# A change to a kernel

A Trainium2 kernel in raw Bass. Each change is traced through the code before it is run; then its result is given, and at the end why.

## The inputs

From the reference program:

~~~python
D_MODEL = 2048
BATCH = 1
SEQ = 256
DEPTH = 2
N_MEM = 256
MEM_HEADS = 4
MEM_HEAD_DIM = 128
MEM_WIDTH = MEM_HEADS * MEM_HEAD_DIM
MIX_WIDTH = D_MODEL
TOKEN_WIDTH = MIX_WIDTH - MEM_WIDTH
POOL_GROUPS = 4
POOL_WINDOWS = (2, 4, 8, 16)
POOL_GROUP_DIM = TOKEN_WIDTH // POOL_GROUPS
MLA_HEADS = 12
QK_NOPE_DIM = 128
QK_ROPE_DIM = 64
V_HEAD_DIM = 128
Q_LORA_RANK = 512
KV_LORA_RANK = 512
ROPE_THETA = 10000.0
Q_BLOCK = 128
MLA_SCALE = (QK_NOPE_DIM + QK_ROPE_DIM) ** -0.5
MLA_IN_WIDTH = Q_LORA_RANK + KV_LORA_RANK + QK_ROPE_DIM + MEM_WIDTH
MLA_OUT_WIDTH = MLA_HEADS * V_HEAD_DIM + MEM_WIDTH
D_FF = 5632
CONV_WIDTH = 3
N_POOL_LAYERS = (DEPTH + 1) // 2
N_MLA_LAYERS = DEPTH // 2
ALPHA = (2 * DEPTH) ** 0.25
BETA = (8 * DEPTH) ** -0.25
LN_EPS = 1e-5
RMS_EPS = 1e-6
kernel_name = "hybrid_pool_mla_memory_encoder"
~~~

The reference program's inputs, by name, type and shape:

~~~text
x: float32 [1, 256, 2048]
mem: float32 [1, 256, 2048]
positions: int32 [1, 256]
pool_w_in: float32 [1, 2048, 2048]
pool_group_w: float32 [1, 4, 384, 384]
pool_scale: float32 [1, 1536]
pool_w_out: float32 [1, 2048, 2048]
mla_w_in: float32 [1, 2048, 1600]
mla_q_norm_g: float32 [1, 512]
mla_kv_norm_g: float32 [1, 512]
mla_w_uq: float32 [1, 512, 2304]
mla_w_uk: float32 [1, 512, 1536]
mla_w_uv: float32 [1, 512, 1536]
mla_w_out: float32 [1, 2048, 2048]
mem_w_kv: float32 [2, 2048, 1024]
ln1_g: float32 [2, 2048]
ln1_b: float32 [2, 2048]
ln2_g: float32 [2, 2048]
ln2_b: float32 [2, 2048]
ffn_w_up: float32 [2, 2048, 11264]
ffn_conv_w: float32 [2, 3, 11264]
ffn_conv_b: float32 [2, 11264]
ffn_w_down: float32 [2, 5632, 2048]
~~~

## The kernel

This version passes the check below. Parts that the changes do not touch are left out, as marked.

~~~python
from contextlib import ExitStack
import concourse.bass as bass
from concourse import mybir
P = 128
F32 = mybir.dt.float32
F32R = mybir.dt.float32r
I32 = mybir.dt.int32
ALU = mybir.AluOpType
ACT = mybir.ActivationFunctionType
AX_X = mybir.AxisListType.X
RING = 4
UNIT = 1024
BANK = 512
HEAD = 128
ROPE = 64
WINDOWS = (2, 4, 8, 16)
PAD = 8
MAGIC = 1.5 * 2.0 ** 23
TWO_PI_PARTS = (6.28125, 1.9350051879882812e-03, 3.0199159819e-07)
class Steps:
    def __init__(self, engine, sem):
        self.engine, self.sem, self.n, self.turn = engine, sem, 0, 0
    def done(self, instruction):
        instruction.then_inc(self.sem, 1)
        self.n += 1
        return self.n
    def wait(self, n=None):
        self.engine.wait_ge(self.sem, (self.n if n is None else n) + self.turn)
    def loop(self, i, per_turn):
        self.first, self.per_turn = self.n, per_turn
        self.turn = i * per_turn
    def end_loop(self, turns):
        assert self.n - self.first == self.per_turn, (self.n - self.first, self.per_turn)
        self.turn = 0
        self.n = self.first + self.per_turn * turns
def encoder_trunk(nc, x, mem, positions, pool_w_in, pool_group_w, pool_scale, pool_w_out, mla_w_in,
                  mla_q_norm_g, mla_kv_norm_g, mla_w_uq, mla_w_uk, mla_w_uv, mla_w_out, mem_w_kv,
                  ln1_g, ln1_b, ln2_g, ln2_b, ffn_w_up, ffn_conv_w, ffn_conv_b, ffn_w_down, inv_freq, out):
    _, S, D = x.shape
    DEPTH = ffn_w_up.shape[0]
    FF = ffn_w_down.shape[1]
    KC = D // P
    FC = FF // P
    TB = S // P
    MEM_HEADS = mem_w_kv.shape[2] // (2 * HEAD)
    MLA_HEADS = mla_w_uk.shape[2] // HEAD
    QL = mla_w_uq.shape[1]
    LC = QL // P
    POOL_CH = D - MEM_HEADS * HEAD
    POOL_CHUNKS = POOL_CH // P
    GC = POOL_CHUNKS // len(WINDOWS)
    ALPHA = (2 * DEPTH) ** 0.25
    MEM_SCALE = HEAD ** -0.5
    MLA_SCALE = (HEAD + ROPE) ** -0.5
    assert (S, D, DEPTH, FC, MEM_HEADS, MLA_HEADS, LC) == (256, 2048, 2, 44, 4, 12, 4)
    UG = KC // 2
    DG = FC // 2
    FG = FC // 4
    U_IN0 = 2 * UG
    U_K = [0, U_IN0 + 4 * UG]
    U_GW = U_K[1] + UG
    U_OUT = [U_GW + 6, 0]
    U_V = [UG, U_OUT[0] + 4 * UG]
    U_UP = [U_V[1] + UG, 0]
    U_DOWN = [U_UP[0] + 2 * FG * UG, 0]
    U_IN1 = U_DOWN[0] + 4 * DG
    U_UQ = U_IN1 + 3 * UG + 2
    U_QR = U_UQ + 6
    U_UK = U_QR + 3
    U_UV = U_UK + 6
# ... lines 71 to 73 left out
    U_END = U_DOWN[1] + 4 * DG
    G_IN0, G_GW, G_OUT0 = 2, 7, 10
    G_K, G_V = [0, 6], [1, G_OUT0 + 4]
# ... lines 77 to 79 left out
    G_UQ = G_IN1 + 4
    G_QR = G_UQ + 3
    G_UK = G_QR + 2
    G_UV = G_UK + 3
    G_OUT1 = G_UV + 3
    G_OUT = [G_OUT0, G_OUT1]
    G_UP = [G_UP0, G_OUT1 + 4]
    G_DOWN = [G_DOWN0, G_OUT1 + 4 + 2 * FG]
    H_K, H_IN0 = [0, 5], 1
    H_GW = H_K[1] + 1
    H_OUT = [H_GW + 3, 0]
    H_UP = [H_OUT[0] + 3, 0]
    H_DOWN = [H_UP[0] + 2 * FG, 0]
    H_IN1 = H_DOWN[0] + 3
    H_UQ = H_IN1 + 4
    H_QR = H_UQ + 3
    H_UK = H_QR + 2
# ... lines 97 to 99 left out
    kv_scratch = nc.dram_tensor("kv_scratch", (P, 8 * S), F32, kind="Internal").ap()
    with ExitStack() as ctx:
        def sb(name, shape, dt=F32):
            return ctx.enter_context(nc.sbuf_tensor(name, shape, dt))
        def sem(name):
            return ctx.enter_context(nc.semaphore(name))
# ... lines 106 to 109 left out
        KB = 1024
# ... lines 111 to 114 left out
        XY = base0
        AR = XY + KC * 2 * S * 4
        TR = AR + FC * 2 * S * 4
        assert nc.sbuf_base == TR + 3088 * 4, (nc.sbuf_base, TR)
        def at(name, shape, offset, dt=F32):
            return nc.alloc_sbuf_tensor_at(name, shape, dt, offset=offset)
        xy = at("xy", [P, KC, 2 * S], XY, F32R)
        act_hl = at("act_hl", [P, FC, 2 * S], AR, F32R)
        first_half = [at(f"first_half{k}", [P, 4, S], o) for k, o in ((0, AR + 32 * KB), (1, XY), (2, AR), (3, XY))]
        squares = [at(f"squares{k}", [P, 4, S], o + 4 * KB) for k, o in ((0, AR + 32 * KB), (1, XY), (2, AR), (3, XY))]
        sum_d = [at(f"sum_d{k}", [P, 4, S], o + 8 * KB) for k, o in ((0, AR + 32 * KB), (1, XY), (2, AR), (3, XY))]
        sum_dd = [at(f"sum_dd{k}", [P, 4, S], o + 12 * KB) for k, o in ((0, AR + 32 * KB), (1, XY), (2, AR), (3, XY))]
        mem_hl = at("mem_hl", [P, KC, 2 * S], AR, F32R)
        mem_rows = at("mem_rows", [P, TB, D], AR + 32 * KB)
        kv_mem = [at(f"kv_mem{l}", [P, 2, 4 * S], o) for l, o in ((0, AR + 49 * KB), (1, AR + 57 * KB))]
        x_rows = at("x_rows", [P, TB, D], AR + 65 * KB)
        conv_rows = at("conv_rows", [FC * 2, DEPTH, 4, P], AR + 81 * KB)
        ln_rows = at("ln_rows", [P, P], AR + 85 * KB)
        misc_rows = at("misc_rows", [POOL_CHUNKS + 2 * LC, P], AR + 85 * KB + 512)
        pos_i = at("pos_i", [P, S], AR + 86 * KB, I32)
        angle = at("angle", [P, S], AR + 87 * KB)
        turns = at("turns", [P, S], TR + 8 * KB)
        q_mem = [at("q_mem0", [P, 4, S], AR + 32 * KB + 13056), at("q_mem1", [P, 4, S], AR + 74 * KB)]
        u_pad = at("u_pad", [P, POOL_CHUNKS, S + 2 * PAD], AR + 32 * KB)
        win = [at(f"win{k}", [P, GC, S + 2 * PAD], TR + KB + 3264 * k) for k in range(2)]
        y_pool = [at(f"y_pool{k}", [P, 4, S], AR + (32 + 4 * k) * KB) for k in range(2)]
        pooled = at("pooled", [P, POOL_CHUNKS, 2 * S], AR + 65 * KB, F32R)
# ... lines 142 to 145 left out
        k_rope = at("k_rope", [P, 1, S], AR + 24 * KB)
        k_swap = at("k_swap", [P, 1, S], AR + 25 * KB)
        q_rope = at("q_rope", [P, MLA_HEADS // 2, S], AR + 26 * KB)
        q_swap = at("q_swap", [P, MLA_HEADS // 2, S], AR + 32 * KB)
        q_nope = at("q_nope", [P, MLA_HEADS, S], AR + 38 * KB)
        k_nope = at("k_nope", [P, MLA_HEADS, S], AR + 50 * KB)
        v_mla = at("v_mla", [P, TB, MLA_HEADS * HEAD], AR + 62 * KB)
        kv_back = at("kv_back", [P, 2, 4 * S], AR + 78 * KB)
        out_rows = at("out_rows", [P, TB, D], AR)
        h_pad = at("h_pad", [P, 4, S + 2], TR)
        gate = at("gate", [P, 4, S], TR + 4128)
        val = at("val", [P, 4, S], TR + 4128 + 4 * KB)
        probs = [at(f"probs{k}", [P, TB, S], TR + KB + 2 * KB * k) for k in range(3)]
        probs_t = [at(f"probs_t{k}", [P, TB, S], TR + 7 * KB + 2 * KB * k) for k in range(2)]
        soft = at("soft", [P, 4, 2 * 16], TR + 11 * KB)
        shift, mean, var, std, rstd, mean_sq, fold_a = [at(n, [P, S], TR + KB * k) for k, n in enumerate(
            ["shift", "mean", "var", "std", "rstd", "mean_sq", "fold_a"])]
        fold_b = at("fold_b", [P, 2, S], TR + 7 * KB)
        conv_col = sb("conv_col", [P, DEPTH, 4, 2 * FC])
        ln_col = sb("ln_col", [P, 4, DEPTH, KC])
        misc_col = sb("misc_col", [P, POOL_CHUNKS + 2 * LC])
        ident = sb("ident", [P, P])
        ones = sb("ones", [P, P])
        cos_t = sb("cos_t", [P, 1, S])
        sin_t = sb("sin_t", [P, 1, S])
        sign = sb("sign", [P, 1])
# ... lines 172 to 176 left out
        ps = ctx.enter_context(nc.psum_tensor("ps", [P, 8, BANK], F32))
# ... lines 178 to 208 left out
        neg_max = sem("neg_max")
# ... lines 210 to 251 left out
        pool_step = sem("pool_step")
        block = ctx.enter_context(nc.Block())
        def bank_set(g):
            return (g % 2) * 4
        def first_cols(g, nb=4):
            return ps[:, bank_set(g):bank_set(g) + nb, 0:S]
        def second_cols(g, nb=4):
            return ps[:, bank_set(g):bank_set(g) + nb, S:2 * S]
        def stat_banks(k):
            b = bank_set(LN_AT[k][4]) + 2
            return b, b + 1
        def head_bank(l, kind, n):
            n = {"scores": n % 3, "turned": 3 + n % 3, "out": 6 + n % 2}[kind]
            return (n + 4 * (1 - l)) % 8
        def wide(t, n):
            return t.to_broadcast([P, n, S])
        LN_AT = [(0, 0, U_OUT[0], UG, G_OUT[0], H_OUT[0]), (0, 1, U_DOWN[0], DG, G_DOWN[0], H_DOWN[0]),
                 (1, 0, U_OUT[1], UG, G_OUT[1], H_OUT[1]), (1, 1, U_DOWN[1], DG, G_DOWN[1], H_DOWN[1])]
        OUT_TURN = POOL_CHUNKS // 2
        SINGLES = 4
        PIECES = [(c, 1) for c in range(SINGLES)] + [(c, 2) for c in range(SINGLES, KC, 2)]
        NP = len(PIECES)
        EARLY = 3
        U_NEXT = [U_V[1], U_IN1, U_UP[1], U_END]
        def pieces_in(j):
            return sum(c <= 2 * j + 1 for c, _ in PIECES)
        def splits_after(k, p):
            if k == 0:
                return min(U_NEXT[0] + RING + 2 + p, U_UP[0] + RING + 2)
            first_left = RING if p > 1 else RING - 1
            return U_NEXT[k] + max(first_left, min(PIECES[p][0] // 2, RING + 2 if k != 1 else KC))
        HEADS = [[("mem", h) for h in range(MEM_HEADS)],
                 [("mem", h) for h in range(MEM_HEADS)] + [("mla", h) for h in range(MLA_HEADS)]]
        HEAD0 = [0, MEM_HEADS]
        def y_chunk(l, n):
            kind, h = HEADS[l][n]
            return POOL_CHUNKS + h if kind == "mem" else h
        def n_loads(u):
            if U_QR <= u < U_QR + 3:
                return LC
            return 2 if U_GW <= u < U_GW + 6 or U_IN1 + 2 * UG <= u < U_IN1 + 2 * UG + 2 or U_UQ <= u < U_QR else 1
        def landed(u):
            return 16 * sum(n_loads(v) for v in range(u % RING, u + 1, RING))
        @block.sync
        def _(sp):
            def load(u, src, turn=0):
                s = u % RING
                if u >= RING:
                    sp.wait_ge(lo_ready, u - RING + 1 + turn)
                sp.dma_start(raw[:, s, :].rearrange("p (a b) -> p a b", a=2), src).then_inc(raw_landed[s], 16)
            def load_parts(u, parts):
                s = u % RING
                assert len(parts) == n_loads(u)
                sp.wait_ge(lo_ready, u - RING + 1)
                for cols, n, src in parts:
                    if cols is None:
                        dst = raw[:, s, :].rearrange("p (c w) -> p c w", c=8)[:, :, n * ROPE:(n + 1) * ROPE]
                    else:
                        dst = raw[:, s, cols].rearrange("p (a b) -> p a b", a=n)
                    sp.dma_start(dst, src).then_inc(raw_landed[s], 16)
            def rows(w):
                return w.rearrange("(c p) n -> p c n", p=P)
            def load_groups(u0, w, cols, n_units, first=0):
                for g, c in enumerate(cols):
                    for j in range(n_units):
                        r = 2 * ((j + first) % n_units)
                        load(u0 + g * n_units + j, rows(w)[:, r:r + 2, c:c + 512])
            def load_group_loop(u0, w, n_groups, n_units):
                with sp.Fori(0, n_groups // 2) as i:
                    for g in range(2):
                        for j in range(n_units):
                            load(u0 + g * n_units + j,
                                 rows(w)[:, 2 * j:2 * j + 2,
                                         bass.ds(i * 1024 + g * 512, 512)],
                                 i * (2 * n_units))
# ... lines 327 to 358 left out
            def load_ffn(l):
                with sp.Fori(0, FG) as i:
                    for h in range(2):
                        for j in range(UG):
                            load(U_UP[l] + h * UG + j,
                                 rows(ffn_w_up[l])[:, 2 * j:2 * j + 2, bass.ds(i * 512 + h * FF, 512)], i * (2 * UG))
                load_group_loop(U_DOWN[l], ffn_w_down[l], 4, DG)
# ... lines 366 to 410 left out
            def skip(n):
                state[0] = n
            return to, skip
        @block.scalar
        def _(act):
            step = Steps(act, act_step)
            def split(u, turn, turn16):
                s = u % RING
                act.wait_ge(raw_landed[s], landed(u) + turn16)
                if u >= RING:
                    act.wait_ge(units_done, u - RING + 1 + turn)
                act.activation(w_hi[:, s, :], raw[:, s, :], ACT.Copy).then_inc(hi_ready, 1)
            split_to, skip_to = walk(act, split)
            def half_out(e, g, dst, nb=4):
                split_to(e + RING)
                act.wait_ge(units_done, e)
                act.activation(dst, first_cols(g, nb), ACT.Copy).then_inc(halves, 1)
# ... lines 428 to 436 left out
            def memory_keys(l):
                half_out(U_K[l] + UG, G_K[l], kv_mem[l][:, 0, :].rearrange("p (a b) -> p a b", a=4))
# ... lines 439 to 443 left out
                act.activation(res[:, 2 * j:2 * j + 2, :], bank, ACT.Copy)
                act.activation(xy[:, 2 * j:2 * j + 2, 0:S], bank, ACT.Copy).then_inc(x_hi, 1)
            def attention(l):
                heads, h0 = HEADS[l], HEAD0[l]
                n = len(heads)
                for s in range(n + 3):
                    if s < n:
                        scale = MEM_SCALE if heads[s][0] == "mem" else MLA_SCALE
                        act.wait_ge(neg_max, h0 + s + 1)
                        if s >= 3:
                            act.wait_ge(probs_turned, h0 + s - 2)
                        for t in range(TB):
                            ins = act.activation(probs[s % 3][:, t, :], ps[:, head_bank(l, "scores", s), t * S:(t + 1) * S], ACT.Exp,
                                                 bias=soft[:, 1, 2 * s + t:2 * s + t + 1], scale=scale,
                                                 accum_out=soft[:, 2, 2 * s + t:2 * s + t + 1])
                        ins.then_inc(exps, 1)
                    if 2 <= s < n + 2:
                        h = s - 2
                        act.wait_ge(probs_turned, h0 + h + 1)
                        if h >= 2:
                            act.wait_ge(heads_out, h0 + h - 1)
                        act.activation(probs_t[h % 2][:].rearrange("p a b -> p (a b)"),
                                       ps[:, head_bank(l, "turned", h), :], ACT.Copy).then_inc(probs_t_ready, 1)
                    if s >= 3:
                        h = s - 3
                        act.wait_ge(heads_out, h0 + h + 1)
                        act.activation(xy[:, y_chunk(l, h), 0:S], ps[:, head_bank(l, "out", h), 0:S],
                                       ACT.Copy).then_inc(y_hi, 1)
            def layer_norm(k):
                l, which, u0, n_units, g0, _ = LN_AT[k]
                for g in range(3):
                    if g:
                        act.wait_ge(evacuated, g0 + g)
                    if g == 1:
                        split_to(u0 + 2 * n_units + 1)
                        act.wait_ge(stat_done, 3 * k + 1)
                        act.activation(shift[:], ps[:, stat_banks(k)[0], 0:S], ACT.Copy, scale=1.0 / 512) \
                            .then_inc(shift_ready, 1)
                    half_out(u0 + (g + 1) * n_units, g0 + g, first_half[k][:])
                    if g == 1:
                        for gg, dst in ((0, sum_dd[k]), (1, squares[k])):
                            split_to(u0 + 2 * n_units + RING + gg + 1)
                            act.wait_ge(shifted, 4 * k + gg + 1)
                            act.activation(dst[:], res[:, 4 * gg:4 * gg + 4, :], ACT.Square).then_inc(squared, 1)
                    if g == 2:
                        act.wait_ge(sq_used, 2 * k + 1)
                        act.wait_ge(evacuated, g0 + 3)
                        act.activation(squares[k][:], res[:, 8:12, :], ACT.Square).then_inc(squared, 1)
                step.wait()
                step.done(act.activation(sqrt_warm[:], eps[:], ACT.Sqrt))
                split_to(u0 + 4 * n_units + RING - 1)
                act.wait_ge(sq_used, 2 * k + 2)
                for h in range(2):
                    act.wait_ge(shifted, 4 * k + 3 + h)
                    act.activation(squares[k][:, 2 * h:2 * h + 2, :], res[:, 12 + 2 * h:14 + 2 * h, :],
                                   ACT.Square).then_inc(squared, 1)
                if k == 0:
                    split_to(U_NEXT[0] + RING + 1)
                act.wait_ge(var_ready, k + 1)
                act.activation(std[:], var[:], ACT.Sqrt, bias=eps[:, 0:1]).then_inc(std_ready, 1)
                if k == 0:
                    split_to(U_NEXT[0] + RING + 2)
                gain, bias = ln_col[:, 2 * which, l, :], ln_col[:, 2 * which + 1, l, :]
                def add_bias(p):
                    c = PIECES[p][0]
                    if k < 3:
                        act.wait_ge(x_ready, KC // 2 + NP * k + p + 1)
                    act.activation(res[:, c, :], res[:, c, :], ACT.Identity, bias=bias[:, c:c + 1]).then_inc(affine, 1)
                for p, (c0, n) in enumerate(PIECES):
                    if p == SINGLES and k < 3:
                        add_bias(p - 1)
                    act.wait_ge(normed, NP * k + p + 1)
                    if n == 2:
                        for c in range(c0, c0 + n):
                            ins = act.activation(res[:, c, :], res[:, c, :], ACT.Identity, scale=gain[:, c:c + 1],
                                                 bias=bias[:, c:c + 1])
                        ins.then_inc(affine, 1)
                        if k < 3:
                            act.wait_ge(affine, NP * k + p + 1)
                            act.activation(xy[:, c0:c0 + n, 0:S], res[:, c0:c0 + n, :], ACT.Copy).then_inc(x_hi, 1)
                    elif k == 3:
                        add_bias(p)
                    else:
                        act.activation(xy[:, c0, 0:S], res[:, c0, :], ACT.Identity, bias=bias[:, c0:c0 + 1]) \
                            .then_inc(x_hi, 1)
                        if p:
                            add_bias(p - 1)
                    split_to(splits_after(k, p))
            def ffn(l):
                u0 = U_UP[l]
                A = RING + 2
# ... lines 535 to 538 left out
                    def ahead(a, b):
                        for j in range(a, b):
                            split(u0 + j, i * (2 * UG), i * (2 * UG // RING * 16))
# ... lines 542 to 550 left out
                    ahead(2 * UG + RING, 2 * UG + A)
                    act.wait_ge(product, i + (FG * l + 1))
                    act.wait_ge(kv_saved, 16)
                    act.activation(act_hl[:, bass.ds(i * 4, 4), 0:S], val[:], ACT.Copy).then_inc(act_hi, 1)
                skip_to(u0 + A + 2 * FG * UG)
            half_out(U_IN0 + UG, G_IN0, q_mem[0][:])
            act.wait_ge(pads_ready, 1)
            for g in range(3):
                half_out(U_IN0 + (2 + g) * UG, G_IN0 + 1 + g, u_pad[:, 4 * g:4 * g + 4, PAD:PAD + S])
            for k in range(len(WINDOWS)):
                if k == 3:
                    memory_keys(1)
                split_to(min(U_K[1] + RING + 3 * k, U_GW + RING))
                act.wait_ge(pool_diff, k + 1)
                act.activation(pooled[:, GC * k:GC * k + GC, 0:S], u_pad[:, GC * k:GC * k + GC, PAD:PAD + S],
                               ACT.Copy).then_inc(pool_hi, 1)
            attention(0)
            for g in range(3):
                split_to(U_GW + 2 * (g + 1) + RING)
                act.wait_ge(units_done, U_GW + 2 * (g + 1))
                if g == 2:
                    act.wait_ge(pool_y_ready, 1)
                for b in range(4):
                    ins = act.activation(y_pool[g % 2][:, b, :], ps[:, bank_set(G_GW + g) + b, 0:S], ACT.Copy,
                                         scale=misc_col[:, 4 * g + b:4 * g + b + 1])
                ins.then_inc(halves, 1)
                act.wait_ge(evacuated, G_GW + g + 1)
                act.activation(xy[:, 4 * g:4 * g + 4, 0:S], y_pool[g % 2][:], ACT.Copy).then_inc(pool_y_hi, 1)
            layer_norm(0)
            act.wait_ge(evacuated, G_V[1] + 1)
            act.dma_start(kv_scratch, kv_mem[1][:].rearrange("p a b -> p (a b)")).then_inc(kv_saved, 16)
            ffn(0)
            layer_norm(1)
            def latent_norm(n, e, g, gains):
                if n:
                    act.wait_ge(latent_ready, n)
                half_out(e, g, latent[:])
                act.wait_ge(evacuated, g + 1)
                act.activation(latent_sq[:], latent[:], ACT.Square).then_inc(lat_sq, 1)
# ... lines 590 to 599 left out
            def swap_halves(g, src, dst, quarters=range(4)):
                act.wait_ge(evacuated, g + 1)
                for q in quarters:
                    r, w = 32 * (q ^ 1), 32 * q
                    ins = act.activation(dst[w:w + 32, :, :], src[r:r + 32, :, :], ACT.Copy)
                ins.then_inc(swapped, 1)
# ... lines 606 to 619 left out
            split_to(U_OUT[1] + RING)
            attention(1)
            layer_norm(2)
            ffn(1)
# ... lines 624 to 629 left out
        def _(dve):
            step = Steps(dve, dve_step)
            def split(u, turn, turn16):
                s = u % RING
                dve.wait_ge(hi_ready, u + 1 + turn)
                dve.tensor_tensor(w_lo[:, s, :], raw[:, s, :], w_hi[:, s, :], ALU.subtract).then_inc(lo_ready, 1)
            split_to, skip_to = walk(dve, split)
            def add_half(e, g, h, dst, nb=4):
                split_to(e + RING)
                dve.wait_ge(halves, h + 1)
                dve.tensor_tensor(dst, dst, second_cols(g, nb), ALU.add).then_inc(evacuated, 1)
            def rows_out(e, g, dst):
                split_to(e + RING)
                dve.wait_ge(units_done, e)
                b = bank_set(g)
                dve.tensor_copy(dst, ps[:, b:b + TB, :]).then_inc(evacuated, 1)
            for j in range(KC // 2):
                dve.wait_ge(mem_hi, j + 1)
# ... lines 648 to 672 left out
            def heads_of(t):
                return t.rearrange("p (a b) -> p a b", a=4)
            def memory_keys(l):
                add_half(U_K[l] + UG, G_K[l], H_K[l], heads_of(kv_mem[l][:, 0, :]))
            def memory_values(l):
                rows_out(U_V[l] + UG, G_V[l], kv_mem[l][:, 1, :].rearrange("p (a b) -> p a b", a=TB))
            memory_keys(0)
            memory_values(0)
            def x_lo(c, n, src):
                dve.tensor_tensor(xy[:, c:c + n, S:2 * S], src, xy[:, c:c + n, 0:S], ALU.subtract).then_inc(x_ready, 1)
# ... lines 683 to 692 left out
            def attention(l):
                heads, h0 = HEADS[l], HEAD0[l]
                n = len(heads)
                for s in range(n + 3):
                    if s < n:
                        scale = MEM_SCALE if heads[s][0] == "mem" else MLA_SCALE
                        c = slice(2 * s, 2 * s + TB)
                        dve.wait_ge(scores_ready, h0 + s + 1)
                        scores = ps[:, head_bank(l, "scores", s), :].rearrange("p (a b) -> p a b", a=TB)
                        step.done(dve.tensor_reduce(soft[:, 0, c], scores, AX_X, ALU.max))
                        step.wait()
                        dve.tensor_scalar(soft[:, 1, c], soft[:, 0, c], -scale, None, ALU.mult).then_inc(neg_max, 1)
                    if 1 <= s <= n:
                        c = slice(2 * (s - 1), 2 * (s - 1) + TB)
                        dve.wait_ge(exps, h0 + s)
                        step.done(dve.reciprocal(soft[:, 3, c], soft[:, 2, c]))
                        step.wait()
                        for t in range(TB):
                            i = 2 * (s - 1) + t
                            ins = dve.tensor_scalar(probs[(s - 1) % 3][:, t, :], probs[(s - 1) % 3][:, t, :],
                                                    soft[:, 3, i:i + 1], None, ALU.mult)
                        ins.then_inc(probs_ready, 1)
                    if s >= 3:
                        h = s - 3
                        dve.wait_ge(y_hi, h0 + h + 1)
                        y = xy[:, y_chunk(l, h), :]
                        dve.tensor_tensor(y[:, S:2 * S], ps[:, head_bank(l, "out", h), 0:S], y[:, 0:S], ALU.subtract) \
                            .then_inc(y_ready, 1)
            def layer_norm(k):
                l, which, u0, n_units, g0, h0 = LN_AT[k]
                def chunks(g):
                    return res[:, 4 * g:4 * g + 4, :]
# ... lines 725 to 823 left out
            def ffn(l):
                u0 = U_UP[l]
                A = RING + 2
# ... lines 827 to 829 left out
                def convolve(dst, chunk, between=lambda: None):
                    def col(t, b):
                        return conv_col[:, l, t, bass.ds(chunk + b, 1)]
                    done = [step.done(dve.tensor_scalar(dst[:, b, :], h_pad[:, b, 1:S + 1], col(1, b), col(3, b),
                                                        ALU.mult, ALU.add)) for b in range(4)]
                    for t in (0, 2):
                        between()
                        for b in range(4):
                            step.wait(done[b])
                            done[b] = step.done(dve.scalar_tensor_tensor(
                                out=dst[:, b, :], in0=h_pad[:, b, t:t + S], scalar=col(t, b), in1=dst[:, b, :],
                                op0=ALU.mult, op1=ALU.add))
# ... lines 842 to 844 left out
                    def ahead(n):
                        for j in range(at_[0], n):
                            split(u0 + j, i * (2 * UG), 0)
                        at_[0] = n
                    def hidden(half):
                        g = G_UP[l] + half
                        dve.wait_ge(halves, i * 2 + (H_UP[l] + half + 1))
                        dve.tensor_tensor(h_pad[:, :, 1:S + 1], h_pad[:, :, 1:S + 1], second_cols(g), ALU.add) \
                            .then_inc(evacuated, 1)
                        dve.wait_ge(evacuated, i * 2 + (g + 1))
# ... lines 855 to 865 left out
                    dve.tensor_tensor(val[:], val[:], gate[:], ALU.mult).then_inc(product, 1)
                    dve.wait_ge(act_hi, i + (FG * l + 1))
                    a = act_hl[:, bass.ds(i * 4, 4), :]
                    dve.tensor_tensor(a[:, :, S:2 * S], val[:], a[:, :, 0:S], ALU.subtract).then_inc(act_ready, 1)
                step.end_loop(FG)
                skip_to(u0 + A + 2 * FG * UG)
            add_half(U_IN0 + UG, G_IN0, H_IN0, q_mem[0][:])
            for g in range(3):
                add_half(U_IN0 + (2 + g) * UG, G_IN0 + 1 + g, H_IN0 + 1 + g, u_pad[:, 4 * g:4 * g + 4, PAD:PAD + S])
            for k in range(len(WINDOWS)):
                if k == 3:
                    memory_keys(1)
                split_to(min(U_K[1] + RING + 3 * k, U_GW + RING))
                u = u_pad[:, GC * k:GC * k + GC, PAD:PAD + S]
                dve.wait_ge(windowed, k + 1)
                dve.tensor_tensor(u, win[(k + 1) % 2][:, :, PAD:PAD + S], u, ALU.subtract).then_inc(pool_diff, 1)
                dve.wait_ge(pool_hi, k + 1)
                p = pooled[:, GC * k:GC * k + GC, :]
                dve.tensor_tensor(p[:, :, S:2 * S], u, p[:, :, 0:S], ALU.subtract).then_inc(pooled_ready, 1)
            attention(0)
            for g in range(3):
                split_to(U_GW + 2 * (g + 1) + RING)
                dve.wait_ge(halves, H_GW + g + 1)
                yp = y_pool[g % 2]
                for b in range(4):
                    ins = dve.scalar_tensor_tensor(out=yp[:, b, :], in0=ps[:, bank_set(G_GW + g) + b, S:2 * S],
                                                   scalar=misc_col[:, 4 * g + b:4 * g + b + 1], in1=yp[:, b, :],
                                                   op0=ALU.mult, op1=ALU.add)
                ins.then_inc(evacuated, 1)
                dve.wait_ge(pool_y_hi, g + 1)
                y = xy[:, 4 * g:4 * g + 4, :]
                dve.tensor_tensor(y[:, :, S:2 * S], yp[:], y[:, :, 0:S], ALU.subtract).then_inc(pool_y_ready, 1)
            layer_norm(0)
            memory_values(1)
            ffn(0)
            layer_norm(1)
            def latent_norm(n, e, g, h):
                add_half(e, g, h, latent[:])
                dve.wait_ge(lat_sq, n + 1)
                sq = latent_sq
                step.done(dve.tensor_tensor(sq[:, 0:2, :], sq[:, 0:2, :], sq[:, 2:4, :], ALU.add))
                step.wait()
# ... lines 908 to 921 left out
            def rotate(n, t, swap, width):
                dve.wait_ge(swapped, (1, 3)[n - 1])
                step.done(dve.tensor_tensor(t[:], t[:], cos_t[:].to_broadcast([P, width, S]), ALU.mult))
                step.done(dve.tensor_tensor(swap[:], swap[:], sin_t[:].to_broadcast([P, width, S]), ALU.mult))
                step.wait()
                dve.tensor_tensor(t[:], t[:], swap[:], ALU.add).then_inc(rope_ready, 1)
# ... lines 928 to 943 left out
            split_to(U_OUT[1] + RING)
            attention(1)
            layer_norm(2)
            ffn(1)
            layer_norm(3)
        @block.gpsimd
        def _(pool):
            step = Steps(pool, pool_step)
            step.done(pool.memset(ident[:], 0.0))
            step.wait()
            step.done(pool.affine_select(out=ident[:], in_=ident[:], compare_op=ALU.not_equal, fill=1.0, base=0,
                                         pattern=[[-1, P]], channel_multiplier=1))
            step.wait()
# ... lines 957 to 998 left out
        def _(pe):
            def multiply(u, g, rhs, chunks, nb=4, width=512, first=False, last=False, turn=0, narrow=False):
                s, b0 = u % RING, bank_set(g)
                pe.wait_ge(lo_ready, u + 1 + turn)
                for c in range(chunks):
                    x_hl = rhs(c)
                    end = last and c == chunks - 1
                    for b in range(nb):
# ... lines 1007 to 1009 left out
                        if narrow:
                            pe.matmul(bank[:, 0:S], hi, x_hl[:, 0:S], start=first and c == 0, stop=False)
                            pe.matmul(bank[:, 0:S], hi, x_hl[:, S:2 * S], start=False, stop=False)
                            ins = pe.matmul(bank[:, 0:S], lo, x_hl[:, 0:S], start=False, stop=end)
# ... lines 1014 to 1016 left out
                        else:
                            pe.matmul(bank, hi, x_hl, start=first and c == 0, stop=False)
                            ins = pe.matmul(bank[:, S:2 * S], lo, x_hl[:, 0:S], start=False, stop=False)
                ins.then_inc(units_done, 1)
            def multiply_rows(u, g, lhs, chunks, first=False, last=False):
                s, b0 = u % RING, bank_set(g)
                pe.wait_ge(lo_ready, u + 1)
                for c in range(chunks):
                    x_hl = lhs(c)
                    hi, lo = w_hi[:, s, c * 512:(c + 1) * 512], w_lo[:, s, c * 512:(c + 1) * 512]
                    for t in range(TB):
                        x_hi_, x_lo_ = x_hl[:, t * P:(t + 1) * P], x_hl[:, S + t * P:S + (t + 1) * P]
                        end = last and c == chunks - 1
                        pe.matmul(ps[:, b0 + t, :], x_hi_, hi, start=first and c == 0, stop=False)
                        pe.matmul(ps[:, b0 + t, :], x_lo_, hi, start=False, stop=False)
                        ins = pe.matmul(ps[:, b0 + t, :], x_hi_, lo, start=False, stop=end)
                ins.then_inc(units_done, 1)
            def banks_free(g, turn=0):
                pe.wait_ge(evacuated, g - 1 + turn)
            def xy_chunk(j):
                return lambda c: xy[:, 2 * j + c, :]
            def column_sums(bank, src):
                return pe.matmul(ps[:, bank, 0:S], ones[:], src, start=True, stop=True)
            pe.wait_ge(consts_ready, 1)
            for j in range(KC // 2):
                pe.wait_ge(mem_landed[j // 2], 16)
                for c in range(2):
                    for t in range(TB):
                        ins = pe.transpose(ps[:, j, c * S + t * P:c * S + (t + 1) * P],
                                           mem_rows[:, t, (2 * j + c) * P:(2 * j + c + 1) * P], ident[:])
                ins.then_inc(mem_turned, 1)
            def memory_group(u, g, kind):
                for j in range(UG):
                    pe.wait_ge(mem_ready, j + 1)
                    (multiply, multiply_rows)[kind](u + j, g, lambda c: mem_hl[:, 2 * j + c, :], 2,
                                                    first=j == 0, last=j == UG - 1)
            for kind in range(2):
                pe.wait_ge(mem_ready, 4 * (kind + 1))
# ... lines 1055 to 1057 left out
            for j in range(KC // 2):
                if j >= 4:
                    pe.wait_ge(x_ready, j - 3)
                for c in range(2):
                    for t in range(TB):
                        ins = pe.transpose(ps[:, j % 4, c * S + t * P:c * S + (t + 1) * P],
                                           x_rows[:, t, (2 * j + c) * P:(2 * j + c + 1) * P], ident[:])
                ins.then_inc(x_turned, 1)
            pe.wait_ge(params_landed, 16 * (4 * DEPTH + 7))
            for l in range(DEPTH):
                pe.wait_ge(x_ready, 5 + l)
                for t in range(4):
                    ins = pe.transpose(ps[:, l, t * 2 * FC:(t + 1) * 2 * FC], conv_rows[:, l, t, :],
                                       ident[0:2 * FC, 0:2 * FC])
                ins.then_inc(params_turned, 1)
            pe.wait_ge(x_ready, 7)
            n_misc = POOL_CHUNKS + 2 * LC
            pe.transpose(ps[:, 2, 0:P], ln_rows[:], ident[:])
            pe.transpose(ps[:, 2, P:P + n_misc], misc_rows[:], ident[0:n_misc, 0:n_misc]).then_inc(params_turned, 1)
            def attention(l):
                heads, h0 = HEADS[l], HEAD0[l]
                n = len(heads)
                kv = (kv_mem[0], kv_back)[l]
                for s in range(n + 3):
                    if s < n:
                        kind, h = heads[s]
                        if kind == "mla" and h == 0:
                            pe.wait_ge(rope_ready, 2)
                        if s >= 3:
                            pe.wait_ge(exps, h0 + s - 2)
                        q = q_mem[l][:, h, :] if kind == "mem" else q_nope[:, h, :]
                        k = kv[:, 0, h * S:(h + 1) * S] if kind == "mem" else k_nope[:, h, :]
                        for t in range(TB):
                            bank = ps[:, head_bank(l, "scores", s), t * S:(t + 1) * S]
                            rot = kind == "mla"
                            ins = pe.matmul(bank, q[:, t * P:(t + 1) * P], k, start=True, stop=not rot)
                            if rot:
                                r = ROPE * (h % 2)
                                ins = pe.matmul(bank, q_rope[r:r + ROPE, h // 2, t * P:(t + 1) * P],
                                                k_rope[r:r + ROPE, 0, :], start=False, stop=True)
                        ins.then_inc(scores_ready, 1)
                    if s == 2:
                        pe.wait_ge(evacuated, (G_GW, G_OUT[1])[l])
                    if 2 <= s < n + 2:
                        h = s - 2
                        pe.wait_ge(probs_ready, h0 + h + 1)
                        if h >= 3:
                            pe.wait_ge(probs_t_ready, h0 + h - 2)
                        for m in range(TB):
                            for t in range(TB):
                                ins = pe.transpose(ps[:, head_bank(l, "turned", h), m * S + t * P:m * S + (t + 1) * P],
                                                   probs[h % 3][:, t, m * P:(m + 1) * P], ident[:])
                        ins.then_inc(probs_turned, 1)
                    if s >= 3:
                        n_, (kind, h) = s - 3, heads[s - 3]
                        pe.wait_ge(probs_t_ready, h0 + n_ + 1)
                        if n_ >= 2:
                            pe.wait_ge(y_ready, h0 + n_ - 1)
                        for m in range(TB):
                            v = kv[:, 1, m * 512 + h * HEAD:m * 512 + (h + 1) * HEAD] if kind == "mem" \
                                else v_mla[:, m, h * HEAD:(h + 1) * HEAD]
                            ins = pe.matmul(ps[:, head_bank(l, "out", n_), 0:S], v, probs_t[n_ % 2][:, m, :],
                                            start=m == 0, stop=m == TB - 1)
                        ins.then_inc(heads_out, 1)
            def early_sums(k):
                b_d, b_dd = stat_banks(k)
                pe.wait_ge(sums_ready, 2 * k + 2)
                pe.matmul(ps[:, b_d, 0:S], ones[:], fold_a[:], start=True, stop=False)
                pe.matmul(ps[:, b_dd, 0:S], ones[:], sum_dd[k][:, 0, :], start=True, stop=False)
            def last_sums(k):
                for i, (bank, rows_) in enumerate(zip(stat_banks(k), ((sum_d[k], (0, 1)), (squares[k], (0, 2))))):
                    for h in range(2):
                        pe.wait_ge(tail_sum, 4 * k + 2 * i + h + 1)
                        ins = pe.matmul(ps[:, bank, 0:S], ones[:], rows_[0][:, rows_[1][h], :], start=False, stop=h == 1)
                    ins.then_inc(stat_done, 1)
            def mix_out(l):
                k = 2 * l
                n_heads = HEAD0[l] + len(HEADS[l])
                for g in range(4):
# ... lines 1137 to 1142 left out
                    for j in range(UG):
# ... lines 1144 to 1156 left out
                        if g == 3 and j == 4:
                            early_sums(k)
                        multiply(U_OUT[l] + g * UG + j, gg, lambda cc: xy[:, c + cc, :], 2, first=j == 0,
                                 last=j == UG - 1, narrow=g == 3)
                if l == 0:
                    g = G_V[1]
                    banks_free(g)
                    for j in range(UG):
                        if j == 1:
                            last_sums(0)
                        multiply_rows(U_V[1] + j, g, lambda c: mem_hl[:, 2 * j + c, :], 2, first=j == 0,
                                      last=j == UG - 1)
                else:
                    last_sums(k)
            def ffn(l):
                k = 2 * l + 1
                with pe.Fori(0, FG) as i:
                    for h in range(2):
# ... lines 1175 to 1178 left out
                        for j in range(UG):
                            if h == 0:
                                pe.wait_ge(x_ready, KC // 2 + NP * 2 * l + pieces_in(j))
                            multiply(U_UP[l] + h * UG + j, g, xy_chunk(j), 2, first=j == 0, last=j == UG - 1,
                                     turn=i * (2 * UG))
                flat = act_hl[:].rearrange("p a b -> p (a b)")
                loops = (DG - 6) // RING
                for g in range(4):
# ... lines 1187 to 1190 left out
                    for j in range(2):
                        pe.wait_ge(act_ready, FG * l + 1)
                        multiply(u + j, gg, lambda c: act_hl[:, 2 * j + c, :], 2, first=j == 0, narrow=g == 3)
                    pe.wait_ge(act_ready, FG * l + FG - 2)
                    with pe.Fori(0, loops) as i:
# ... lines 1196 to 1210 left out
            for g in range(4):
                banks_free(G_IN0 + g)
                for j in range(UG):
                    if g == 0:
                        pe.wait_ge(x_ready, j + 1)
                        if j == 0:
                            pe.wait_ge(x_ready, 8)
                    multiply(U_IN0 + g * UG + j, G_IN0 + g, xy_chunk(j), 2, first=j == 0, last=j == UG - 1)
            banks_free(G_K[1])
            memory_group(U_K[1], G_K[1], 0)
# ... lines 1221 to 1316 left out
LN_EPS = 1e-5
RMS_EPS = 1e-6
_INS = ["x", "mem", "positions", "pool_w_in", "pool_group_w", "pool_scale", "pool_w_out", "mla_w_in", "mla_q_norm_g",
        "mla_kv_norm_g", "mla_w_uq", "mla_w_uk", "mla_w_uv", "mla_w_out", "mem_w_kv", "ln1_g", "ln1_b", "ln2_g",
        "ln2_b", "ffn_w_up", "ffn_conv_w", "ffn_conv_b", "ffn_w_down"]
def kernel(**inputs):
# ... lines 1323 to 1328 left out
    for name in _INS:
        a = _np.ascontiguousarray(inputs[name])
        arrays[f"in_{name}_dram"] = a
        args.append(nc.dram_tensor(f"in_{name}_dram", a.shape, _mybir.dt.from_np(a.dtype), kind="ExternalInput").ap())
    half = ROPE // 2
    freqs = _np.float32(10000.0) ** (-_np.arange(0, ROPE, 2, dtype=_np.float32) / _np.float32(ROPE))
    arrays["rotary_freq"] = _np.ascontiguousarray(_np.tile(freqs, P // half).reshape(P, 1).astype(_np.float32))
    args.append(nc.dram_tensor("rotary_freq", (P, 1), _mybir.dt.float32, kind="ExternalInput").ap())
    shape = inputs["x"].shape
    args.append(nc.dram_tensor("out_0_dram", shape, _mybir.dt.float32, kind="ExternalOutput").ap())
# ... lines 1339 to 1342 left out
~~~

## The check

Each version is built for the chip and then run in the instruction-level simulator with its race detector on. The run must end, and the outputs must be finite and agree with the reference within bounds. A version can fail by a data race, a semaphore race, a deadlock, NaN or inf, wrong values, a read of memory that it has not written, or a refusal by the build. The simulator fills memory that was never written with NaN and refuses most reads of bytes that still belong to an earlier tile.

## Change 1, to the kernel above

~~~diff
--- before.py
+++ after.py
@@ -155,8 +155,8 @@
         h_pad = at("h_pad", [P, 4, S + 2], TR)
         gate = at("gate", [P, 4, S], TR + 4128)
         val = at("val", [P, 4, S], TR + 4128 + 4 * KB)
-        probs = [at(f"probs{k}", [P, TB, S], TR + KB + 2 * KB * k) for k in range(3)]
-        probs_t = [at(f"probs_t{k}", [P, TB, S], TR + 7 * KB + 2 * KB * k) for k in range(2)]
+        probs, probs_t = [[[at(f"{name}{l}{k}", [P, TB, S], o + 2 * KB * (first + k)) for k in range(n)]
+                           for l, o in ((0, XY), (1, TR + KB))] for name, first, n in (("probs", 0, 3), ("probs_t", 3, 2))]
         soft = at("soft", [P, 4, 2 * 16], TR + 11 * KB)
         shift, mean, var, std, rstd, mean_sq, fold_a = [at(n, [P, S], TR + KB * k) for k, n in enumerate(
             ["shift", "mean", "var", "std", "rstd", "mean_sq", "fold_a"])]
@@ -453,7 +453,7 @@
                         if s >= 3:
                             act.wait_ge(probs_turned, h0 + s - 2)
                         for t in range(TB):
-                            ins = act.activation(probs[s % 3][:, t, :], ps[:, head_bank(l, "scores", s), t * S:(t + 1) * S], ACT.Exp,
+                            ins = act.activation(probs[l][s % 3][:, t, :], ps[:, head_bank(l, "scores", s), t * S:(t + 1) * S], ACT.Exp,
                                                  bias=soft[:, 1, 2 * s + t:2 * s + t + 1], scale=scale,
                                                  accum_out=soft[:, 2, 2 * s + t:2 * s + t + 1])
                         ins.then_inc(exps, 1)
@@ -462,7 +462,7 @@
                         act.wait_ge(probs_turned, h0 + h + 1)
                         if h >= 2:
                             act.wait_ge(heads_out, h0 + h - 1)
-                        act.activation(probs_t[h % 2][:].rearrange("p a b -> p (a b)"),
+                        act.activation(probs_t[l][h % 2][:].rearrange("p a b -> p (a b)"),
                                        ps[:, head_bank(l, "turned", h), :], ACT.Copy).then_inc(probs_t_ready, 1)
                     if s >= 3:
                         h = s - 3
@@ -560,13 +560,13 @@
             for k in range(len(WINDOWS)):
                 if k == 3:
                     memory_keys(1)
+                    attention(0)
                 split_to(min(U_K[1] + RING + 3 * k, U_GW + RING))
                 act.wait_ge(pool_diff, k + 1)
                 act.activation(pooled[:, GC * k:GC * k + GC, 0:S], u_pad[:, GC * k:GC * k + GC, PAD:PAD + S],
                                ACT.Copy).then_inc(pool_hi, 1)
-            attention(0)
             for g in range(3):
-                split_to(U_GW + 2 * (g + 1) + RING)
+                split_to(U_GW + 2 * (g + 1) + RING - 1)
                 act.wait_ge(units_done, U_GW + 2 * (g + 1))
                 if g == 2:
                     act.wait_ge(pool_y_ready, 1)
@@ -574,6 +574,7 @@
                     ins = act.activation(y_pool[g % 2][:, b, :], ps[:, bank_set(G_GW + g) + b, 0:S], ACT.Copy,
                                          scale=misc_col[:, 4 * g + b:4 * g + b + 1])
                 ins.then_inc(halves, 1)
+                split_to(U_GW + 2 * (g + 1) + RING)
                 act.wait_ge(evacuated, G_GW + g + 1)
                 act.activation(xy[:, 4 * g:4 * g + 4, 0:S], y_pool[g % 2][:], ACT.Copy).then_inc(pool_y_hi, 1)
             layer_norm(0)
@@ -709,7 +710,7 @@
                         step.wait()
                         for t in range(TB):
                             i = 2 * (s - 1) + t
-                            ins = dve.tensor_scalar(probs[(s - 1) % 3][:, t, :], probs[(s - 1) % 3][:, t, :],
+                            ins = dve.tensor_scalar(probs[l][(s - 1) % 3][:, t, :], probs[l][(s - 1) % 3][:, t, :],
                                                     soft[:, 3, i:i + 1], None, ALU.mult)
                         ins.then_inc(probs_ready, 1)
                     if s >= 3:
@@ -875,6 +876,7 @@
             for k in range(len(WINDOWS)):
                 if k == 3:
                     memory_keys(1)
+                    attention(0)
                 split_to(min(U_K[1] + RING + 3 * k, U_GW + RING))
                 u = u_pad[:, GC * k:GC * k + GC, PAD:PAD + S]
                 dve.wait_ge(windowed, k + 1)
@@ -882,9 +884,8 @@
                 dve.wait_ge(pool_hi, k + 1)
                 p = pooled[:, GC * k:GC * k + GC, :]
                 dve.tensor_tensor(p[:, :, S:2 * S], u, p[:, :, 0:S], ALU.subtract).then_inc(pooled_ready, 1)
-            attention(0)
             for g in range(3):
-                split_to(U_GW + 2 * (g + 1) + RING)
+                split_to(U_GW + 2 * (g + 1) + RING - 1)
                 dve.wait_ge(halves, H_GW + g + 1)
                 yp = y_pool[g % 2]
                 for b in range(4):
@@ -892,6 +893,7 @@
                                                    scalar=misc_col[:, 4 * g + b:4 * g + b + 1], in1=yp[:, b, :],
                                                    op0=ALU.mult, op1=ALU.add)
                 ins.then_inc(evacuated, 1)
+                split_to(U_GW + 2 * (g + 1) + RING)
                 dve.wait_ge(pool_y_hi, g + 1)
                 y = xy[:, 4 * g:4 * g + 4, :]
                 dve.tensor_tensor(y[:, :, S:2 * S], yp[:], y[:, :, 0:S], ALU.subtract).then_inc(pool_y_ready, 1)
@@ -1106,7 +1108,7 @@
                         for m in range(TB):
                             for t in range(TB):
                                 ins = pe.transpose(ps[:, head_bank(l, "turned", h), m * S + t * P:m * S + (t + 1) * P],
-                                                   probs[h % 3][:, t, m * P:(m + 1) * P], ident[:])
+                                                   probs[l][h % 3][:, t, m * P:(m + 1) * P], ident[:])
                         ins.then_inc(probs_turned, 1)
                     if s >= 3:
                         n_, (kind, h) = s - 3, heads[s - 3]
@@ -1116,7 +1118,7 @@
                         for m in range(TB):
                             v = kv[:, 1, m * 512 + h * HEAD:m * 512 + (h + 1) * HEAD] if kind == "mem" \
                                 else v_mla[:, m, h * HEAD:(h + 1) * HEAD]
-                            ins = pe.matmul(ps[:, head_bank(l, "out", n_), 0:S], v, probs_t[n_ % 2][:, m, :],
+                            ins = pe.matmul(ps[:, head_bank(l, "out", n_), 0:S], v, probs_t[l][n_ % 2][:, m, :],
                                             start=m == 0, stop=m == TB - 1)
                         ins.then_inc(heads_out, 1)
             def early_sums(k):
~~~

### Trace

1. Hunks in order.
 - Allocation: `probs` and `probs_t` become per-layer lists. Layer 0 sits at `XY`, layer 1 at `TR + KB` as before.
 - ACT `attention`: Exp and probs_t writes go through `[l]`.
 - ACT pool loop: `attention(0)` moves to k == 3, after `memory_keys(1)`.
 - ACT GW loop: `split_to` is one unit shorter, and the last unit is split after `halves`.
 - DVE `attention`: `probs[l]`.
 - DVE pool loop: the same move.
 - DVE GW loop: the same split change, with the last unit after `evacuated`.
 - PE `attention`: `probs[l]` and `probs_t[l]` are read. PE order is untouched.

2. Addresses. A probs tile is 2*256*4 = 2 KiB. For l = 0, probs covers XY+0..6 KiB and probs_t (first = 3) XY+6..10 KiB. For l = 1, probs covers TR+1..7 KiB and probs_t TR+7..11 KiB, equal to the old offsets. `soft` at TR+11 KiB is untouched. The names probs00..probs12 and probs_t00..probs_t11 are distinct. No bytes are added, because these are views at fixed offsets.

3. Is every `probs` use indexed by layer? Exp, the probs_t copy, DVE `tensor_scalar`, the PE transpose and the PE value matmul all are. Each byte is written under its own name before the read: Exp writes probs[0][s % 3], DVE scales it, PE reads it after `probs_ready`. Operands stay F32 SBUF, legal for all three engines.

4. Why the old place blocked an early attention: `win` covers TR+1024..4288 and 4288..7552, over old probs at TR+1024. With k = 3 still pending, window results may be live during attention(0). The new probs(0) leaves TR; `soft` at TR+11264..11776 lies beyond 7552. That overlap is gone.

5. New overlap: an `xy` chunk is 512*4 = 2 KiB, so layer-0 probs covers xy chunks 0..2 and probs_t chunks 3 and 4. Could Exp overwrite input chunks that PE still reads in U_IN0? Exp waits `neg_max >= 1`, which DVE raises after `scores_ready >= 1`, raised by an attention matmul. PE has multiplied all four IN0 groups earlier in its stream, and K1 follows them. The TensorE page of the Trainium skill states that matmuls start and complete in program order, so all IN0 reads are finished. DVE's x_lo writes reached PE through `x_ready` before those matmuls. The early end is closed.

6. Does attention(0) itself write xy chunks 0..4? `y_chunk(0, n)` is 12 + h, that is chunks 12..15. No.

7. Late end: the g = 0 `pool_y_hi` copy writes xy chunks 0..3 and g = 1 writes 4..7. ACT's attention finishes with `act.wait_ge(heads_out, h0 + h + 1)` at h = 3, value 4. That matmul is after every transpose and value matmul on PE, so no probs or probs_t read remains. DVE's scaling writes precede PE's transposes through `probs_ready`. DVE's lo halves come after `pool_y_hi`. Ordered.

8. Slot reuse in attention for n = 4: s = 0, 1, 2 fill probs 0, 1, 2. s = 3 waits `probs_turned >= 1` before reusing slot 0. probs_t[0] is rewritten at h = 2 after `heads_out >= 1`. The values match the former ones, with only addresses changed.

9. Does the move create a wait cycle? PE at s == 2 waits `evacuated >= 7`, groups 0..6. Group 6 is G_K[1], evacuated in DVE `memory_keys(1)`, which precedes the new call. ACT's half of group 6 precedes its call also, waiting `units_done >= 56`; PE prints `memory_group(U_K[1], ...)` right after IN0. Thus 7 is reached.

10. The position of PE's attention(0) is in lines left out. Bank evidence: GW group 7 uses banks 4..7, and scores for l = 0 use banks 4, 5, 6. Group 7 is evacuated on DVE only after attention(0), in the old code too. GW before attention would destroy its sums, so PE must run attention first. An unseen wait on `pooled_ready >= 4` ahead of attention would hang, but nothing printed shows one.

11. Weight units: after k = 2 the split reached min(58, 60) = 58. `memory_keys(1)` splits to 48+8+4 = 60 on both engines. Unit 59 needs `units_done >= 56`, met by K1 alone. The later k = 3 `split_to(60)` therefore does nothing (`walk` is partly left out; its exclusive bound fits `half_out`). Attention has no splits, so nothing starves.

12. k = 3 after attention: ACT waits `pool_diff >= 4`; DVE waits `windowed >= 4`, raises pool_diff 4, then waits pool_hi 4. ACT and DVE run the same order. GpSimd's lines are left out, but its window k = 3 could depend only on earlier pool_diff values for slot reuse, and 1..3 are raised before attention.

13. Could y_pool overwrite u_pad while k = 3 is late? y_pool covers u_pad bytes 0..8191; k = 3 occupies chunks 9..11, bytes 9792..13055. Moreover ACT passes its own k = 3 copy first. No overlap with the delayed window.

14. GW splits, g = 0: the first split reaches 61, last unit 60 needing `units_done >= 57`. Then ACT waits 58, writes y_pool, raises halves, and splits unit 61 needing 58, already met. Its raw slot needs `lo_ready >= 58`; DVE has already split through unit 60. DVE's copy of 61 waits `hi_ready >= 62`, raised before ACT waits on `evacuated`, which DVE has raised earlier. For g = 1 the same holds with 60/62. For g = 2 the target is 66 in total, as before, so layer_norm(0) starts from the same count. No cycle.

15. Out banks 2, 3 before GW group 8: `banks_free(8)` only asks evacuated 7, in both orders; the actual guard is in left-out lines. The change delays pooled_ready 4 and lowers the value of no printed wait. DVE's `step` counter still advances in program order, since the pool loop has no `step.done`.

16. Later TR users: `shift` and the other layer_norm tiles overlay win. ACT reaches layer_norm only after `pool_diff >= 4`, so the last win read is over. DVE's own tiles follow its wait for `pool_hi` 4, which ACT raises after that `pool_diff` wait; GpSimd's part is left out.

17. Weighing: no certain fault was found. The riskiest access is Exp into xy chunks 0..2, closed by `act.wait_ge(neg_max, ...)` through `scores_ready` at the early end and by the `heads_out` wait at the late end. Residual doubt lies in the unseen PE and GpSimd waits around attention(0). The forecast is a pass.

Verdict before the run: it passes the check (chance of passing: 83 in 100).

### Result

The version passed the check.

## Why change 1 passed

A near version failed with a data race:

~~~text
RaceCondition: Single-core race (core 0)
WRITE(probs0_102) without proper synchronization with prior op READ(win0_81) which is Pool instruction #53, but this WRITE is only synchronized with Pool instructions through #50.
Prior Instruction I-5689 :  PL TensorTensor wait:S[pool_step]>=10 out=[dt.float32@win1_82_set+4:[[816, 128], [272, 3], [1, 264]]] in=[dt.float32@win0_81_set+2:[[816, 128], [272, 3], [1, 264]], dt.float32@win0_81_set+6:[[816, 128], [272, 3], [1, 264]]] op=AluOpType.add  update:S[pool_step]++1
[cut]
~~~

From that version to this one (the hunks that bear on the fault; 4 others are left out):

~~~diff
--- before.py
+++ after.py
@@ -156,6 +156,6 @@
         gate = at("gate", [P, 4, S], TR + 4128)
         val = at("val", [P, 4, S], TR + 4128 + 4 * KB)
-        probs = [at(f"probs{k}", [P, TB, S], TR + KB + 2 * KB * k) for k in range(3)]
-        probs_t = [at(f"probs_t{k}", [P, TB, S], TR + 7 * KB + 2 * KB * k) for k in range(2)]
+        probs, probs_t = [[[at(f"{name}{l}{k}", [P, TB, S], o + 2 * KB * (first + k)) for k in range(n)]
+                           for l, o in ((0, XY), (1, TR + KB))] for name, first, n in (("probs", 0, 3), ("probs_t", 3, 2))]
         soft = at("soft", [P, 4, 2 * 16], TR + 11 * KB)
         shift, mean, var, std, rstd, mean_sq, fold_a = [at(n, [P, S], TR + KB * k) for k, n in enumerate(
@@ -454,5 +454,5 @@
                             act.wait_ge(probs_turned, h0 + s - 2)
                         for t in range(TB):
-                            ins = act.activation(probs[s % 3][:, t, :], ps[:, head_bank(l, "scores", s), t * S:(t + 1) * S], ACT.Exp,
+                            ins = act.activation(probs[l][s % 3][:, t, :], ps[:, head_bank(l, "scores", s), t * S:(t + 1) * S], ACT.Exp,
                                                  bias=soft[:, 1, 2 * s + t:2 * s + t + 1], scale=scale,
                                                  accum_out=soft[:, 2, 2 * s + t:2 * s + t + 1])
~~~

Calling `attention(0)` at `k == 3` starts the softmax before DVE's `dve.wait_ge(windowed, k + 1)` for the last window, while Pool may still use `win`. In the kernel before the change, all four of those waits came earlier in DVE's stream than `neg_max`, which Exp waits for. That ordered the shared bytes, and the move removes it for the fourth window.

The near version kept probs 0 at `TR + KB`, exactly where `win[0]` starts. The message names that pair: `WRITE(probs0_102)` against Pool's `READ(win0_81)`, instruction #53, with synchronization only through #50. The writer is likely Exp, since its instruction is cut.

The differing allocation places layer 0 at `XY`: probs in bytes 0 to 6143, probs_t in 6144 to 10239. Layer 1 keeps the old addresses.

The new bytes hold `xy` chunks 0 to 4. Exp waits for `neg_max`, which follows `scores_ready`; PE's input multiplies precede it, and the Trainium skill's TensorE page says matmuls complete in program order. The later `pool_y_hi` copies into `xy` follow ACT's wait for the last `heads_out`. The memory heads write chunks 12 to 15. The deciding rule, ordering of overlapping accesses, comes from the message; the addresses come from the code.

The trace in hindsight. The forecast was right. Step 4 decided it, with steps 5 and 7 closing both ends of the new overlap.

Two reasons are false. Step 16 says that `shift` overlays `win`, but `shift` fills TR to TR+1023 and `win` starts at TR+1024; `mean` through `fold_b` do overlay it, so the ordering it argues for is still needed. Step 15: "the pool loop has no `step.done`"; after the move `attention(0)` runs inside it, with two per head and 8 in all. The loop's remaining own lines have none, and the count still runs in program order.

Steps 10, 12, 15 and 16 rested partly on left-out PE or GpSimd lines. The simulator pass settles their doubts for the checker: no hang on `pooled_ready`, no window cycle and no race at the output banks. The chip was not run.

To carry over. When a phase moves ahead of a wait, check each scratch buffer it writes against buffers at the same offsets whose last users that wait had ordered; after relocating the scratch, check the earlier readers and later writers of its new home.
